# A change to a kernel

A Trainium2 kernel in Tile for eight cores. Each change is traced through the code before it is run; then its result is given, and at the end why.

## The inputs

From the reference program:

~~~python
D_MODEL = 1024
BATCH = 1
SEQ = 512
DEPTH = 1
GRID_W = 64
CTX_LEN = 256
N_MIXERS = 2
EPS = 1e-6
GLA_HEADS = 4
GLA_KDIM = D_MODEL // 2
GLA_VDIM = D_MODEL
GLA_KHEAD = GLA_KDIM // GLA_HEADS
GLA_VHEAD = GLA_VDIM // GLA_HEADS
GLA_GATE_RANK = 16
GLA_GATE_NORM = 16.0
GLA_CHUNK = 64
POOL_WINDOWS = (2, 4, 8, 16)
POOL_GROUP = D_MODEL // len(POOL_WINDOWS)
N_EXPERTS = 16
N_EXPERT_GROUPS = 4
EXPERTS_PER_GROUP = N_EXPERTS // N_EXPERT_GROUPS
TOP_K = 2
D_EXPERT = D_MODEL // 2
kernel_name = 'hybrid_gla_pool_moe_prefix_dit'
_drawn_inputs = setup_float32
def setup_float32(seed: int = 0) -> dict:
    key = jax.random.key(0)
    ks = jax.random.split(key, 24)
    n_gla = len(range(0, DEPTH, N_MIXERS))
    n_pool = len(range(1, DEPTH, N_MIXERS))
    f32 = jnp.float32
    def nrm(k, shape, fan):
        return jax.random.normal(k, shape, f32) * (fan ** -0.5)
    def rnd(k, shape, s):
        return jax.random.normal(k, shape, f32) * s
    return {
        'x': rnd(ks[0], (BATCH, SEQ, D_MODEL), 1.0),
        'c': rnd(ks[1], (BATCH, D_MODEL), 1.0),
        'ctx': rnd(ks[2], (BATCH, CTX_LEN, D_MODEL), 1.0),
        'c_ctx': rnd(ks[3], (D_MODEL,), 1.0),
        'norm1_g': 1.0 + rnd(ks[4], (DEPTH, D_MODEL), 0.02),
        'norm2_g': 1.0 + rnd(ks[5], (DEPTH, D_MODEL), 0.02),
        'w_mod': 0.5 * nrm(ks[6], (DEPTH, D_MODEL, 6 * D_MODEL), D_MODEL),
        'b_mod': rnd(ks[7], (DEPTH, 6 * D_MODEL), 0.02),
        'gla_w_in': nrm(ks[8], (n_gla, D_MODEL, 2 * GLA_KDIM + 2 * GLA_VDIM), D_MODEL),
        'gla_w_gate_a': nrm(ks[9], (n_gla, 2, D_MODEL, GLA_GATE_RANK), D_MODEL),
        'gla_w_gate_b': nrm(ks[10], (n_gla, 2, GLA_GATE_RANK, GLA_KDIM), GLA_GATE_RANK),
        'gla_b_gate': rnd(ks[11], (n_gla, 2, GLA_KDIM), 0.1),
        'gla_norm_g': 1.0 + rnd(ks[12], (n_gla, GLA_VHEAD), 0.02),
        'gla_w_out': nrm(ks[13], (n_gla, GLA_VDIM, D_MODEL), GLA_VDIM),
        'pool_w': nrm(ks[14], (n_pool, len(POOL_WINDOWS), POOL_GROUP, POOL_GROUP), POOL_GROUP),
        'pool_b': rnd(ks[15], (n_pool, len(POOL_WINDOWS), POOL_GROUP), 0.02),
        'pool_scale': 1.0 + rnd(ks[16], (n_pool, D_MODEL), 0.1),
        'w_router': nrm(ks[17], (D_MODEL, N_EXPERTS), D_MODEL),
        'b_router': rnd(ks[18], (N_EXPERTS,), 0.01),
        'w_gate_e': nrm(ks[19], (DEPTH, N_EXPERTS, D_MODEL, D_EXPERT), D_MODEL),
        'w_up_e': nrm(ks[20], (DEPTH, N_EXPERTS, D_MODEL, D_EXPERT), D_MODEL),
        'w_down_e': nrm(ks[21], (DEPTH, N_EXPERTS, D_EXPERT, D_MODEL), D_EXPERT),
        'final_g': 1.0 + rnd(ks[22], (D_MODEL,), 0.02),
    }
def setup_float32(seed=0):
    import zlib
    import numpy as np
    out = dict(_drawn_inputs(seed))
    spreads = {}
    factors = {'c_ctx': 2.894,
     'norm1_g': 3.648,
     'gla_b_gate': 3.54,
     'gla_norm_g': 18.005,
     'final_g': 7.833,
     'norm2_g': 8.0,
     'b_router': 6.634}
    for name, (base, spread) in spreads.items():
        noise = np.random.default_rng([zlib.crc32(name.encode()), seed]).standard_normal(out[name].shape)
        drawn = base * np.exp(spread * noise) if base else spread * noise
        out[name] = jnp.asarray(drawn.astype(out[name].dtype))
    for name, factor in factors.items():
        out[name] = (out[name] * factor).astype(out[name].dtype)
    return out
def setup_inputs():
    return {k: jnp.asarray(v).astype(jnp.bfloat16) for k, v in setup_float32(0).items()}
~~~

## The kernel

This version passes the check below. Parts that the changes do not touch are left out, as marked.

~~~python
import contextlib
import ml_dtypes
import numpy as np
import concourse.bass as bass
from concourse import mybir
F32 = mybir.dt.float32
BF = mybir.dt.bfloat16
U8 = mybir.dt.uint8
I32 = mybir.dt.int32
AF = mybir.ActivationFunctionType
OP = mybir.AluOpType
AX = mybir.AxisListType
ET = mybir.EngineType
GROUPS = [list(range(8))]
EPS = 1e-6
W8 = ("core_a", "core_b", "hbm")
def input_shard_spec():
    return {"w_mod": (None, W8, None), "c": (None, W8), "c_ctx": (W8,)}
def kernel(tc, ins, outs):
    nc = tc.nc
    V, A, P, T, S = nc.vector, nc.scalar, nc.gpsimd, nc.tensor, nc.sync
    out = outs[0]
    with contextlib.ExitStack() as stack:
# ... lines 24 to 29 left out
        def st(shape, dt, name, tag=None):
            return cur[0].tile(shape, dt, name=name, tag=tag or name)
        def et(shape, dt, name, tag=None):
            return early.tile(shape, dt, name=name, tag=tag or name)
        def bank(dt=F32):
            return ps.tile([128, 512] if dt == F32 else [128, 1024], dt, name="bank", tag="bank")
        def block(*outs_):
            cc = blocks.enter_context(
                tc.collective(replica_groups=GROUPS, shared_outs=list(outs_), sems=len(outs_))
            )
            sems = list(cc.sems)
            def send(dst, src, kw):
                r = sems.pop(0)
                n = cc.remote_dma_broadcast_einops(dst, src, remote_sem=r, **kw)
                return lambda: cc.wait_inc(r, n, acquire=[dst])
            return send
        def exchange(*moves):
            send = block(*[m[0] for m in moves])
            for w in [send(*m) for m in moves]:
                w()
            blocks.close()
        blocks = contextlib.ExitStack()
        AG = dict(repeat="R p f -> S p R f")
        A2A = dict(rearrange="R p S f -> S p R f")
        vc = st([128, 2], BF, "vc")
        S.dma_start(out=vc[:, 0:1], in_=ins["c"][0, :].rearrange("(p o) -> p o", o=1))
        A.dma_start(out=vc[:, 1:2], in_=ins["c_ctx"][:].rearrange("(p o) -> p o", o=1))
        wm = st([128, 6144], BF, "wm")
        S.dma_start(out=wm[:, 0:2048], in_=ins["w_mod"][0, :, 0:2048])
        edram = nc.inline_tensor(np.eye(128, dtype=np.float32), name="keye")
        idf_t = st([128, 128], F32, "idf")
        A.dma_start(out=idf_t[:], in_=edram[:, :])
# ... lines 62 to 64 left out
        A.dma_start(out=vb[0:48, :], in_=ins["b_mod"][0, :].rearrange("(k p) -> k p", p=128))
        A.dma_start(out=vb[48:56, :], in_=ins["norm1_g"][0, :].rearrange("(k p) -> k p", p=128))
        A.dma_start(out=vb[56:64, :], in_=ins["norm2_g"][0, :].rearrange("(k p) -> k p", p=128))
        xt = et([128, 6, 1024], BF, "xt")
        S.dma_start(out=xt[:, 2:4, :], in_=ins["x"][0, 0:256, :].rearrange("(t p) d -> p t d", p=128))
        S.dma_start(out=xt[:, 4:6, :], in_=ins["x"][0, 256:512, :].rearrange("(t p) d -> p t d", p=128))
        wcat = et([128, 8, 416], BF, "wcat")
        win = ins["gla_w_in"][0]
        for z in range(2):
            S.dma_start(
                out=wcat[:, :, 16 * z : 16 * z + 16],
                in_=ins["gla_w_gate_a"][0, z].rearrange("(k p) c -> p k c", p=128),
            )
        pid = S.partition_id()
        hd = pid // 2
        half = pid % 2
        onesf_t = st([128, 128], F32, "onesf")
        P.memset(onesf_t[:], 1.0)
        onesf = onesf_t[:]
        idb = st([128, 128], BF, "idb")
        epsb = st([128, 1], F32, "epsb")
        P.memset(epsb[:], EPS)
        oneb = st([128, 1], F32, "oneb")
        P.memset(oneb[:], 1.0)
        wz = st([128, 512], BF, "wz")
        P.memset(wz[:], 0.0)
        def warm(n):
            p = bank()
            for _ in range(n):
                T.matmul(p[:], lhsT=wz[:, 0:128], rhs=wz[:], start=True, stop=True)
        def rsq(o, i, n, scale):
            tmp = st(list(i.shape), F32, n)
            A.activation(tmp[:], i, AF.Ln, bias=epsb[0 : i.shape[0], :], scale=scale)
            A.activation(o, tmp[:], AF.Exp, scale=-0.5)
        cs = st([128, 2], F32, "cs")
        cm = st([128, 2], F32, "cm")
        V.tensor_scalar(cm[:], vc[:], -40.0, None, op0=OP.max)
        A.activation(cs[:], cm[:], AF.Exp, scale=-1.0)
        V.tensor_scalar(cs[:], cs[:], 1.0, None, op0=OP.add)
        V.reciprocal(cs[:], cs[:])
        V.tensor_tensor(cs[:], cs[:], cm[:], OP.mult)
        sc = st([128, 2, 2], BF, "sc")
        V.tensor_copy(sc[:, :, 0], cs[:])
        V.tensor_tensor(sc[:, :, 1], cs[:], sc[:, :, 0], OP.subtract)
        V.tensor_copy(idb[:], idf)
        warm(7)
        pm = bank()
        for b in range(16):
            T.matmul(
# ... lines 114 to 119 left out
        mine1 = st([128, 32], F32, "mine1")
        V.tensor_reduce(mine1[:], pm[:, 0:64].rearrange("p (f h) -> p f h", h=2), axis=AX.X, op=OP.add)
        every1 = st([128, 9, 32], F32, "every1")
        exchange((every1[:, 0:8, :], mine1[:], AG))
        xT = et([128, 8, 768], BF, "xT")
        ssq = st([128, 6], F32, "ssq")
        junk = st([128, 1024], BF, "junk")
        rst = st([128, 6], F32, "rst")
        def xtrans(t):
            pt = bank(dt=BF)
            for k in range(8):
                T.transpose(pt[:, 128 * k : 128 * k + 128], xt[:, t, 128 * k : 128 * k + 128], idb[:])
            return pt
        def xevac(t, pt, e=None):
            o, i = xT[:, :, 128 * t : 128 * t + 128], pt[:].rearrange("p (k c) -> p k c", k=8)
            if e is A:
                A.copy(o, i)
            else:
                V.tensor_copy(o, i)
        def xsq(t):
            A.activation(junk[:], xt[:, t, :], AF.Square, accum_out=ssq[:, t : t + 1])
        warm(2)
        xsq(2)
        xsq(3)
        pts = {t: xtrans(t) for t in (2, 3)}
        xevac(2, pts[2])
        xevac(3, pts[3])
        pv = bank(dt=BF)
        T.transpose(pv[:, 0:64], vb[:], idb[0:64, 0:64])
        vbt = st([128, 64], F32, "vbt")
        pts.update({t: xtrans(t) for t in (4, 5)})
        V.tensor_copy(vbt[:], pv[:, 0:64])
        V.tensor_copy(
            every1[:, 8, :].rearrange("p (b v) -> p b v", v=2), vbt[:, 0:16].unsqueeze(2).to_broadcast([128, 16, 2])
        )
        xevac(4, pts[4])
# ... lines 156 to 160 left out
        S.dma_start(out=gatew[:], in_=mine1[0:1, 0:1])
        S.dma_start(out=wcat[:, :, 32:160], in_=win[:, bass.ds(hd * 128 + 512, 128)].rearrange("(k p) c -> p k c", p=128))
        S.dma_start(out=xt[:, 0:2, :], in_=ins["ctx"][0].rearrange("(t p) d -> p t d", p=128))
        S.dma_start(out=wcat[:, :, 288:416], in_=win[:, bass.ds(hd * 128, 128)].rearrange("(k p) c -> p k c", p=128))
        S.dma_start(out=wcat[:, :, 160:288], in_=win[:, bass.ds(pid * 128 + 1024, 128)].rearrange("(k p) c -> p k c", p=128))
# ... lines 166 to 173 left out
        S.dma_start(out=vb2[0:2, :], in_=ins["gla_b_gate"][0, :, bass.ds(hd * 128, 128)])
        S.dma_start(out=vb2[2:4, :], in_=ins["gla_norm_g"][0].rearrange("(k p) -> k p", p=128))
# ... lines 176 to 180 left out
        S.dma_start(out=selb[:], in_=sbd[:, :])
        tri = (np.arange(128)[None, :] >= np.arange(128)[:, None]).astype(np.float32)
        mdram = nc.inline_tensor(np.concatenate([tri, tri.T], 1).astype(np.uint8), name="kmask")
        msk = st([128, 2, 128], U8, "msk")
        S.dma_start(out=msk[:], in_=mdram[:, :].rearrange("p (a b) -> p a b", a=2))
        wr = st([128, 8, 1024], BF, "wr")
        S.dma_start(out=wr[:], in_=win[:, 2048:3072].rearrange("(k p) c -> p k c", p=128))
        S.dma_start(out=wm[:, 2048:6144], in_=ins["w_mod"][0, :, 2048:6144])
        wo = st([128, 8, 1024], BF, "wo")
        S.dma_start(out=wo[:], in_=ins["gla_w_out"][0].rearrange("(k p) c -> p k c", p=128))
        wrt = st([128, 8, 16], BF, "wrt")
        S.dma_start(out=wrt[:], in_=ins["w_router"].rearrange("(k p) c -> p k c", p=128))
        brt = st([64, 16], BF, "brt")
        S.dma_start(out=brt[:], in_=ins["b_router"][:].partition_broadcast(64))
# ... lines 195 to 202 left out
        S.dma_start(out=dcb[:], in_=ddram[bass.ds(pid, 1)].rearrange("o a b -> (o a) b"))
        tdram = nc.inline_tensor(np.tile((-4.8e-7 * np.arange(16)).astype(np.float32), (64, 1)), name="ktie")
        tie = st([64, 16], F32, "tie")
        S.dma_start(out=tie[:], in_=tdram[:, :])
        brp = st([64, 16], F32, "brp")
        P.tensor_tensor(brp[:], brt[:], tie[:], OP.add)
        fgr = st([128, 128], BF, "fgr")
        S.dma_start(out=fgr[:], in_=ins["final_g"][bass.ds(pid * 128, 128)].partition_broadcast(128))
        w1 = st([128, 4, 8, 256], BF, "w1")
        w3 = st([128, 4, 8, 256], BF, "w3")
        for g in range(4):
            for w, nm in ((w1, "w_gate_e"), (w3, "w_up_e")):
                S.dma_start(
                    out=w[:, g],
                    in_=ins[nm][0, bass.ds(hd + 4 * g, 1), :, bass.ds(half * 256, 256)].rearrange(
                        "o (k p) c -> p (o k) c", p=128
                    ),
                )
        w2 = st([128, 4, 2, 1024], BF, "w2")
        rsq(rst[:, 2:6], ssq[:, 2:6], "rq0", 1.0 / 1024)
        red1 = st([128, 2, 8, 2], F32, "red1")
        V.tensor_reduce(
            red1[:].rearrange("p j k v -> p (j k v)"), every1[:].rearrange("p r f -> p f r"), axis=AX.X, op=OP.add
        )
        ma = st([128, 8, 2], F32, "ma")
        V.scalar_tensor_tensor(
            ma[:], red1[:, 1], 1.0, vbt[:, 48:56].unsqueeze(2).to_broadcast([128, 8, 2]), op0=OP.add, op1=OP.mult
        )
        sh = red1[:, 0]
        gw = [et([128, 8, 2, 2, 16], BF, f"gw{s}") for s in range(2)]
        for s in range(2):
            gt_ = et([128, 8, 32], F32, f"gt{s}")
            g4 = gt_[:].rearrange("p k (z r) -> p k z r", z=2)
            hv = (slice(0, 4), slice(4, 8)) if s == 0 else (slice(0, 8),)
            for v in hv:
                V.tensor_tensor(gt_[:, v], wcat[:, v, 0:32], ma[:, v, s : s + 1].to_broadcast([128, v.stop - v.start, 32]), OP.mult)
            for v in hv:
                V.tensor_copy(gw[s][:, v, :, 0, :], g4[:, v])
            for v in hv:
                V.tensor_tensor(gw[s][:, v, :, 1, :], g4[:, v], gw[s][:, v, :, 0, :], OP.subtract)
        shb = st([128, 8, 2, 2], BF, "shb")
        V.tensor_copy(shb[:, :, :, 0], sh)
        V.tensor_tensor(shb[:, :, :, 1], sh, shb[:, :, :, 0], OP.subtract)
        gz = et([128, 8, 2, 2, 16], BF, "gz")
        P.memset(gz[:], 0.0)
# ... lines 248 to 250 left out
        def rsplit(a, b):
            V.tensor_copy(rhl[:, 0, a:b], rst[:, a:b])
            V.tensor_tensor(rhl[:, 1, a:b], rst[:, a:b], rhl[:, 0, a:b], OP.subtract)
        plo, prb = {}, {}
        def zlow(s, t0, n):
            p = plo.get(s) or bank()
            for k in range(8):
                T.matmul(
                    p[0:64, 0:n],
                    lhsT=gw[s][:, k].rearrange("p z h r -> p (z h r)"),
                    rhs=xT[:, k, t0 : t0 + n],
                    start=(k == 0),
                    stop=(k == 7),
                )
            plo[s] = p
# ... lines 266 to 280 left out
        def modhi(s, a, b, ks=range(8)):
            for k in ks:
                A.activation(wh[s][:, k, a:b], wcat[:, k, 32 + a : 32 + b], AF.Copy, scale=ma[:, k, s : s + 1])
        def modlo(s, a, b, k0=0, k1=8):
            for k in range(k0, k1):
                V.scalar_tensor_tensor(
                    wl[s][:, k, a:b],
                    wcat[:, k, 32 + a : 32 + b],
                    ma[:, k, s : s + 1],
                    wh[s][:, k, a:b],
                    op0=OP.mult,
                    op1=OP.subtract,
                )
        def proj_T(cols, s, t0, n, p=None, ks=range(8)):
            p = p or bank()
            for k in ks:
                for i, w in enumerate((wh[s], wl[s])):
                    T.matmul(
                        p[:, 0:n],
                        lhsT=w[:, k, cols : cols + 128],
                        rhs=xT[:, k, t0 : t0 + n],
                        start=(k == 0 and i == 0),
                        stop=(k == 7 and i == 1),
                    )
            return p
        LAT, CTX = (0, 256, 512), (1, 0, 256)
# ... lines 307 to 314 left out
            T.matmul(
                pb[0:64, 8:12],
                lhsT=gz[:, k].rearrange("p z h r -> p (z h r)"),
                rhs=shb[:, k].rearrange("p a b -> p (a b)"),
                start=(k == 0),
                stop=(k == 7),
            )
        blt = st([64, 4], F32, "blt")
        V.tensor_copy(blt[:], pb[0:64, 8:12])
        blo = st([64, 2], F32, "blo")
        bl2 = blt[:].rearrange("p (v h) -> p v h", h=2)
        V.tensor_tensor(blo[:], bl2[:, :, 0], bl2[:, :, 1], OP.add)
        ptc = [xtrans(0), xtrans(1)]
        xsq(0)
        xsq(1)
        rsq(rst[:, 0:2], ssq[:, 0:2], "rq1", 1.0 / 1024)
        P.tensor_tensor(wh[1][:], wcat[:, :, 32:288], ma[:, :, 1:2].to_broadcast([128, 8, 256]), OP.mult)
        prb[1], plo[1], pk_lat = bank(), bank(), bank()
        proj_T(0, *LAT, p=pk_lat)
        low = et([64, 768], F32, "low")
        lT = et([64, 2, 768], BF, "lT")
        def low1(s, t0, n):
            a, b = t0, t0 + n
            V.tensor_tensor(low[:, a:b], plo[s][0:64, 0:n], rbc[0:64, a:b], OP.mult)
        def low2(s, t0, n):
            a, b = t0, t0 + n
            A.activation(lT[:, 0, a:b], low[:, a:b], AF.Identity, bias=blo[:, s : s + 1])
        def low3(s, t0, n):
            a, b = t0, t0 + n
            V.scalar_tensor_tensor(
                lT[:, 1, a:b], low[:, a:b], blo[:, s : s + 1], lT[:, 0, a:b], op0=OP.add, op1=OP.subtract
            )
        low1(*LAT)
# ... lines 348 to 366 left out
        nbg = st([128, 2], F32, "nbg")
        V.tensor_scalar(nbg[:], vbt2[:, 0:2], -1.0, None, op0=OP.mult)
        pb2 = bank()
        for i, a in enumerate((32, 288)):
# ... lines 371 to 401 left out
        gatez(0, 256, (0, 512))
        gx = et([128, 4, 768], F32, "gx", "xt")
        sp = [gx[:, d] for d in range(2)]
        mz = [gx[:, 2 + d] for d in range(2)]
        def logsig(d):
            for d_, o, n, pz in pzs:
                if d_ == d:
                    A.activation(sp[d][:, o : o + n], pz[:, 0:n], AF.Abs, bias=vbt2[:, d : d + 1])
                    A.activation(mz[d][:, o : o + n], pz[:, 0:n], AF.Relu, bias=nbg[:, d : d + 1], scale=-1.0)
            A.activation(sp[d], sp[d], AF.Exp, scale=-1.0)
            A.activation(sp[d], sp[d], AF.Ln, bias=oneb[:])
        logsig(0)
        pq_lat = proj_T(256, *LAT)
# ... lines 415 to 425 left out
        P.tensor_tensor(wtmp[:], wcat[:, :, 160:288], ma[:, :, 1:2].to_broadcast([128, 8, 128]), OP.mult)
        P.tensor_tensor(wl[1][:, :, 128:256], wtmp[:], wh[1][:, :, 128:256], OP.subtract)
        ppid = P.partition_id()
        own = bass.ds(ppid * 64 + 256, 64)
# ... lines 430 to 439 left out
        P.tensor_copy(hh[:], ho[:])
        P.tensor_tensor(hl[:], ho[:], hh[:], OP.subtract)
        cus, refs, dds, Es = {}, {}, {}, {}
        def gate_scan(d):
            cu = et([128, 769], F32, f"cu{d}")
            P.memset(cu[:, 0:1], 0.0)
            V.tensor_tensor_scan(cu[:, 1:769], mz[d], sp[d], 0.0, op0=OP.add, op1=OP.add)
            cv = cu[:, 1:769] if d == 0 else cu[:, 0:768]
            cus[d] = cv.rearrange("p (c t) -> p c t", t=128)
            ref = st([128, 6], F32, f"ref{d}")
            V.tensor_copy(ref[:], cus[d][:, :, 63] if d == 0 else cus[d][:, :, 64])
            refs[d] = ref
        def gate_rel(d, eng):
            eng.tensor_tensor(
                mz[d].rearrange("p (c t) -> p c t", t=128),
                cus[d],
                refs[d][:].unsqueeze(2).to_broadcast([128, 6, 128]),
                OP.subtract,
            )
            dd = st([128, 5], F32, f"dd{d}")
            eng.tensor_tensor(dd[:], refs[d][:, 1:6], refs[d][:, 0:5], OP.subtract)
            dds[d] = dd
        def gate_clamp(d):
            V.tensor_scalar(mz[d], mz[d], 1280.0, -1280.0, op0=OP.min, op1=OP.max)
        def gate_exp(d):
            m, l = mz[d], sp[d]
            sg = -1.0 / 16 if d == 0 else 1.0 / 16
            la, lb = (256, 768) if d == 0 else (0, 512)
            E = et([128, 512], F32, f"E{d}")
            A.activation(l, m, AF.Exp, scale=-sg)
            A.activation(E[:], m[:, la:lb], AF.Exp, scale=sg)
            A.activation(dds[d][:], dds[d][:], AF.Exp, scale=-1.0 / 16)
            Es[d] = E
        def gate_lat(d):
            E, l = Es[d], sp[d]
            ll = 256 if d == 0 else 0
            V.scalar_tensor_tensor(
                l[:, ll : ll + 512], kr[:, 256:768], bkq[:, 0, 0:1], l[:, ll : ll + 512], op0=OP.add, op1=OP.mult
            )
            V.scalar_tensor_tensor(E[:], qr[:], bkq[:, 1, 0:1], E[:], op0=OP.add, op1=OP.mult)
        def gate_ctx(d):
            cl = 0 if d == 0 else 512
            V.scalar_tensor_tensor(
                sp[d][:, cl : cl + 256], kr[:, 0:256], bkq[:, 0, 1:2], sp[d][:, cl : cl + 256], op0=OP.add, op1=OP.mult
            )
        va = et([128, 6, 128], F32, "va")
        bvb = st([128, 2, 128], F32, "bvb")
        def vmm(p, i, t):
            s = 1 if t < 2 else 0
            for k in range(8):
                for j, w in enumerate((wh[s], wl[s])):
                    T.matmul(
                        p[:, 128 * i : 128 * i + 128],
                        lhsT=xT[:, k, 128 * t : 128 * t + 128],
                        rhs=w[:, k, 128:256],
                        start=(k == 0 and j == 0),
                        stop=(k == 7 and j == 1),
                    )
        def vevac(p, i, t):
            V.scalar_tensor_tensor(
                va[:, t, :],
                p[:, 128 * i : 128 * i + 128],
                rst[:, t : t + 1],
                bvb[:, 1 if t < 2 else 0, :],
                op0=OP.mult,
                op1=OP.add,
            )
# ... lines 507 to 521 left out
        def blk(p):
            return p[:, 0:256].rearrange("p (k t) -> p k t", k=4)
# ... lines 524 to 561 left out
        def scores(d):
            l0 = 256 if d == 0 else 0
            psc = bank()
            for c in range(4):
# ... lines 566 to 575 left out
        def ktrans(d):
            ch = [0, 1, 2, 3, 4] if d == 0 else [5, 4, 3, 2, 1]
            kt = kts[d]
            pk0 = bank()
            p4 = p5[:, 128 * d : 128 * d + 128]
            for i, c in enumerate(ch):
                dst = pk0[:, 128 * i : 128 * i + 128] if i < 4 else p4
                T.transpose(dst, sp[d][:, 128 * c : 128 * c + 128], idf)
            A.copy(kt[:, 0:4, :], pk0[:].rearrange("p (c t) -> p c t", c=4))
            A.copy(kt[:, 4, :], p4)
        def states(d):
            va_idx = [0, 1, 2, 3, 4] if d == 0 else [1, 0, 5, 4, 3]
            pkv = bank()
            kvp = []
            for i in range(5):
                dst = pkv[:, 128 * i : 128 * i + 128] if i < 4 else p5[:, 256 + 128 * d : 384 + 128 * d]
                T.matmul(dst, lhsT=kts[d][:, i, :], rhs=va[:, va_idx[i], 0:128], start=True, stop=True)
                kvp.append(dst)
            U = et([128, 5, 128], F32, f"U{d}", f"cu{d}")
            dd = dds[d]
            dcol = [0, 1, 2, 3, 4] if d == 0 else [4, 3, 2, 1, 0]
            V.tensor_copy(U[:, 0, :], kvp[0])
            for i in range(1, 5):
                V.scalar_tensor_tensor(
                    U[:, i, :], U[:, i - 1, :], dd[:, dcol[i - 1] : dcol[i - 1] + 1], kvp[i], op0=OP.mult, op1=OP.add
                )
                A.activation(Ss[d][:, i - 1, :], U[:, i, :], AF.Copy, scale=dd[:, dcol[i] : dcol[i] + 1])
        p5 = bank()
        scores(0)
# ... lines 605 to 610 left out
        for d in range(2):
            for c in range(4):
                T.matmul(
                    po[:, 128 * c : 128 * c + 128], lhsT=va[:, 2 + c, 0:128], rhs=sco[d][:, c, :], start=(d == 0 and c == 0), stop=False
                )
        for d in range(2):
            for i in range(4):
                c = i if d == 0 else 3 - i
                T.matmul(
                    po[:, 128 * c : 128 * c + 128],
                    lhsT=Ss[d][:, i, :],
                    rhs=Es[d][:, 128 * c : 128 * c + 128],
                    start=False,
                    stop=(d == 1 and i == 3),
                )
        osb = et([128, 512], F32, "osb", "qr")
        osc = float(128 ** -0.5)
        A.activation(osb[:], po[:], AF.Copy, scale=osc)
        oall = st([128, 8, 64], F32, "oall")
        every2 = st([128, 9, 32], F32, "every2")
        send = block(oall[:], every2[:, 0:8, :])
        send(oall[:], osb[:], dict(rearrange="R e (S t) -> S e R t"))()
        V.tensor_copy(every2[:, 8, :], vbt[:, 16:48])
        early_cm.__exit__(None, None, None)
        cur[0] = stack.enter_context(tc.sbuf_pool(name="late", bufs=1, reuse_waits="tile"))
        late = cur[0]
        pr = [bank(), bank()]
        rmm = mmd(pr, wr, [(h, b, k) for bs in (range(0, 4), range(4, 8)) for h in (hh, hl) for b in bs for k in range(8)])
        for m in rmm[0:96]:
            m()
        rr = st([128, 8, 64], F32, "rr")
        sr = st([128, 8, 64], F32, "sr")
        og = st([128, 8, 64], F32, "og")
        osq = st([128, 8, 64], F32, "osq")
        HV = (slice(0, 4), slice(4, 8))
        def sigm(v):
            A.activation(sr[:, v], rr[:, v], AF.Exp, scale=-1.0)
            A.activation(sr[:, v], sr[:, v], AF.Ln, bias=oneb[:])
            A.activation(sr[:, v], sr[:, v], AF.Exp, scale=-1.0)
        V.tensor_scalar(rr[:, HV[0]], blk(pr[0]), -40.0, None, op0=OP.max)
        A.activation(osq[:], oall[:], AF.Square)
        sigm(HV[0])
        oav = oall[:].rearrange("p (h v) t -> p h v t", v=2)
        ogv = og[:].rearrange("p (h v) t -> p h v t", v=2)
        for v in range(2):
            V.tensor_scalar(ogv[:, :, v, :], oav[:, :, v, :], vbt2[:, 2 + v : 3 + v], None, op0=OP.mult)
        V.tensor_tensor(og[:, HV[0]], og[:, HV[0]], rr[:, HV[0]], OP.mult)
        pss = bank()
        oqv = osq[:].rearrange("p (h v) t -> p h v t", v=2)
        for v in range(2):
            T.matmul(pss[:, 0:256].rearrange("p (h t) -> p h t", h=4), lhsT=onesf, rhs=oqv[:, :, v, :], start=(v == 0), stop=(v == 1))
        rsn = st([128, 256], F32, "rsn")
        rsq(rsn[:], pss[:, 0:256], "rqn", 1.0 / 256)
        for m in rmm[96:128]:
            m()
        pm2 = bank()
        for b in range(16, 48):
            T.matmul(
                pm2[:, 2 * b - 32 : 2 * b - 30],
                lhsT=wm[:, 128 * b : 128 * b + 128],
                rhs=sc[:, 0, :],
                start=True,
                stop=True,
            )
        mine2 = st([128, 32], F32, "mine2")
        rsnb = rsn[:].rearrange("p (h t) -> p h t", h=4).unsqueeze(2).to_broadcast([128, 4, 2, 64])
        gt = st([128, 8, 64], F32, "gt")
        gh = st([128, 8, 64], BF, "gth")
        gl = st([128, 8, 64], BF, "gtl")
        for i, v in enumerate(HV):
# ... lines 681 to 685 left out
            if i == 0:
                V.tensor_scalar(rr[:, HV[1]], blk(pr[1]), -40.0, None, op0=OP.max)
                sigm(HV[1])
                V.tensor_reduce(mine2[:], pm2[:, 0:64].rearrange("p (f h) -> p f h", h=2), axis=AX.X, op=OP.add)
                send(every2[:, 0:8, :], mine2[:], AG)()
                blocks.close()
                gatew2 = st([1, 1], F32, "gatew2")
                S.dma_start(out=gatew2[:], in_=mine2[0:1, 0:1])
                for g in range(4):
# ... lines 695 to 699 left out
                    )
            V.tensor_tensor(gl[:, v], gt[:, v], gh[:, v], OP.subtract)
        red2 = st([128, 4, 8], F32, "red2")
        V.tensor_reduce(red2[:].rearrange("p j k -> p (j k)"), every2[:].rearrange("p r f -> p f r"), axis=AX.X, op=OP.add)
        a2 = st([128, 8], F32, "a2")
        V.scalar_tensor_tensor(a2[:], red2[:, 2], 1.0, vbt[:, 56:64], op0=OP.add, op1=OP.mult)
        s2b = st([128, 8, 2], BF, "s2b")
        V.tensor_copy(s2b[:, :, 0], red2[:, 1])
        V.tensor_tensor(s2b[:, :, 1], red2[:, 1], s2b[:, :, 0], OP.subtract)
        shp = st([128, 1], F32, "shp")
        P.tensor_copy(shp[:], red2[:, 1, bass.ds(ppid, 1)])
        py = [bank(), bank()]
# ... lines 712 to 717 left out
            m()
        py = [blk(p) for p in py]
        x1 = st([128, 8, 64], F32, "x1")
        t1 = st([128, 8, 64], F32, "t1")
        t1h = st([128, 8, 64], BF, "t1h")
        t1l = st([128, 8, 64], BF, "t1l")
        sq = st([128, 8, 64], F32, "sq2")
        abv = [a2[:, v].unsqueeze(2).to_broadcast([128, 4, 64]) for v in HV]
        def scaled(i):
            v = HV[i]
            V.tensor_tensor(x1[:, v], py[i], red2[:, 0, v].unsqueeze(2).to_broadcast([128, 4, 64]), OP.mult)
        def added(i):
            v = HV[i]
            V.tensor_tensor(x1[:, v], x1[:, v], xoT[:, v], OP.add)
            P.tensor_tensor(t1[:, v], x1[:, v], abv[i], OP.mult)
            A.activation(sq[:, v], x1[:, v], AF.Square)
        scaled(0)
        added(0)
        scaled(1)
        V.tensor_tensor(t1h[:, HV[0]], x1[:, HV[0]], abv[0], OP.mult)
        added(1)
        V.tensor_tensor(t1h[:, HV[1]], x1[:, HV[1]], abv[1], OP.mult)
        for v in HV:
            V.tensor_tensor(t1l[:, v], t1[:, v], t1h[:, v], OP.subtract)
        x1p = st([128, 8, 128], BF, "x1p")
        P.memset(x1p[:], 0.0)
        P.tensor_copy(x1p[:, :, bass.ds((ppid % 2) * 64, 64)], x1[:])
        pl, pls, plc = bank(), bank(), bank()
        for k in range(8):
            for i in range(2):
                T.matmul(
                    plc[0:64, 0:16],
                    lhsT=s2b[:, k, i : i + 1].to_broadcast([128, 64]),
                    rhs=wrt[:, k, :],
                    start=(k == 0 and i == 0),
                    stop=(k == 7 and i == 1),
                )
        pt2 = [bank(dt=BF), bank(dt=BF)]
        for v in HV:
            for k in range(v.start, v.stop):
                T.matmul(pls[0:64, 0:1], lhsT=sq[:, k, :], rhs=onesf[:, 0:1], start=(k == 0), stop=(k == 7))
            for k in range(v.start, v.stop):
                T.matmul(pl[0:64, 0:16], lhsT=t1h[:, k, :], rhs=wrt[:, k, :], start=(k == 0), stop=False)
            if v.start == 0:
                warm(2)
        for k in range(8):
            T.matmul(pl[0:64, 0:16], lhsT=t1l[:, k, :], rhs=wrt[:, k, :], start=False, stop=(k == 7))
        for k in range(8):
            T.transpose(pt2[k // 4][0:64, 128 * (k % 4) : 128 * (k % 4) + 128], t1h[:, k, :], idb[:])
        cE = st([64, 16], F32, "cE")
        V.tensor_copy(cE[:], plc[0:64, 0:16])
        r2 = st([64, 1], F32, "r2")
        rsq(r2[:], pls[0:64, 0:1], "n2q", 1.0 / 1024)
        hsend = st([64, 8, 128], BF, "hsend")
        pt2 = [p[0:64, 0:512].rearrange("p (k c) -> p k c", k=4) for p in pt2]
        gl_ = st([64, 24], BF, "gl_")
        P.memset(gl_[:], 0.0)
        sg_ = st([64, 16], F32, "sg_")
        V.scalar_tensor_tensor(sg_[:], pl[0:64, 0:16], r2[:], cE[:], op0=OP.mult, op1=OP.add)
        V.tensor_scalar(sg_[:], sg_[:], -80.0, None, op0=OP.max)
        A.activation(sg_[:], sg_[:], AF.Exp, scale=-1.0)
        A.activation(hsend[:, 0:4], pt2[0], AF.Copy, scale=r2[:])
        A.activation(hsend[:, 4:8], pt2[1], AF.Copy, scale=r2[:])
        A.preload_act_table_set("silu_and_others")
        V.tensor_scalar(sg_[:], sg_[:], 1.0, None, op0=OP.add)
        V.reciprocal(sg_[:], sg_[:])
        se = st([64, 16], F32, "se")
        V.tensor_tensor(se[:], sg_[:], brp[:], OP.add)
# ... lines 786 to 790 left out
        gsc = st([64, 4], F32, "gsc")
        V.tensor_reduce(gsc[:], pr6[:], axis=AX.X, op=OP.max)
        gb = st([64, 1], F32, "gb")
        V.tensor_reduce(gb[:], gsc[:], axis=AX.X, op=OP.max)
        V.tensor_scalar(gl_[:, 0:4], gsc[:], gb[:], None, op0=OP.is_ge)
        m1 = st([64, 4], F32, "m1")
        V.tensor_reduce(m1[:], s4, axis=AX.X, op=OP.max)
        e1 = st([64, 4, 4], F32, "e1")
        b4 = lambda ap: ap.unsqueeze(2).to_broadcast([64, 4, 4])
        V.tensor_tensor(e1[:], s4, b4(m1[:]), OP.is_equal)
        V.scalar_tensor_tensor(e1[:], e1[:], -100.0, s4, op0=OP.mult, op1=OP.add)
        m2 = st([64, 4], F32, "m2")
        V.tensor_reduce(m2[:], e1[:], axis=AX.X, op=OP.max)
        hx = st([64, 8, 128], BF, "hx")
        galo = st([64, 8, 4], BF, "galo")
        galt = st([64, 8, 16], BF, "galt")
        hs = [st([128, 8, 258], BF, f"hs{h}") for h in range(2)]
        x1r = st([128, 8, 128], BF, "x1r")
        send = block(hx[:], galo[:], galt[:], hs[0][:], hs[1][:], x1r[:])
        send(hx[:], hsend[:], A2A)()
        send(galo[:], gl_[:, 0:4], AG)()
        V.tensor_tensor(e1[:], s4, b4(m2[:]), OP.is_ge)
        ga = st([64, 16], F32, "ga")
# ... lines 814 to 821 left out
        G = galo[:]
# ... lines 823 to 836 left out
        V.scalar_tensor_tensor(
            ga[:], sg_[:], 1.0, e1[:].rearrange("p g e -> p (g e)"), op0=OP.mult, op1=OP.mult, accum_out=gs[:]
        )
        sl = st([64, 2, 4, 4], F32, "sl")
# ... lines 841 to 846 left out
        V.reciprocal(gs[:], gs[:])
        cnt = st([1, 2, 4], I32, "cnt")
        V.tensor_tensor(sl[:], sl[:], G.rearrange("p (h r) g -> p h r g", h=2), OP.mult)
        V.tensor_scalar(gl_[:, 8:24], ga[:], gs[:], None, op0=OP.mult)
        slot = st([64, 8], F32, "slot")
        V.tensor_reduce(slot[:], sl[:].rearrange("p h r g -> p (h r) g"), axis=AX.X, op=OP.add)
        send(galt[:], gl_[:, 8:24], AG)()
        Pt = st([64, 8, 256], BF, "Pt")
        hsm = st([128, 2, 258], BF, "hsm")
# ... lines 856 to 858 left out
        for h in range(2):
            ph = bank()
            if h:
                V.tensor_scalar(cnt[:, :, 0:2], inc[0:1, :, 4:9:4], 1.0, None, op0=OP.add)
                V.tensor_scalar(cnt[:, :, 2:4], inc[0:1, :, 8:13:4], -1.0, 257.0, op0=OP.mult, op1=OP.add)
            for r in range(4):
                R = 4 * h + r
                V.tensor_scalar(Pt[:, R, :], dcb[:, 128:384], slot[:, R : R + 1], None, op0=OP.is_equal)
                T.matmul(ph[:, 0:256], lhsT=hx[:, R, :], rhs=Pt[:, R, :], start=(r == 0), stop=(r == 3))
            if h:
                warm(2)
            A.activation(hsm[:, h, 1:257], ph[:, 0:256], AF.Identity, bias=shp[:])
            if h == 0:
                send(hs[0][:], hsm[:, 0, :], AG)()
        send(hs[1][:], hsm[:, 1, :], AG)()
        send(x1r[:], xsend[:], A2A)()
        blocks.close()
        gsel = st([64, 8, 16], F32, "gsel")
        V.tensor_tensor(gsel[:], galt[:], dcb[:, 384:400].unsqueeze(1).to_broadcast([64, 8, 16]), OP.mult)
        ghd = st([64, 8], F32, "ghd")
        V.tensor_reduce(ghd[:], gsel[:], axis=AX.X, op=OP.add)
        ghb = st([64, 8], BF, "ghb")
        V.tensor_copy(ghb[:], ghd[:])
# ... lines 882 to 900 left out
        for h in range(2):
            T.move_shape(regs[h], [[(1 if g < 2 else -1, vals[4 * h + g])] for g in range(4)])
        def span(ap, h, g):
            return (ap if g < 2 else ap[:, 257::-1]).shape_from_register(regs[h][g])
        hid = st([128, 2, 2, 258], BF, "hid")
        obs = st([128, 2, 8, 256], BF, "obs")
        rb = st([128, 2, 8, 256], BF, "rb")
        def up(h, f):
            pa, pb_ = bank(), bank()
            for p, w in ((pa, w1), (pb_, w3)):
                for g in (1, 2, 0, 3):
                    for k in range(8):
                        T.matmul(
                            span(p[:, 0:258], h, g),
                            lhsT=w[:, g, k, 128 * f : 128 * f + 128],
                            rhs=span(hs[h][:, k, :], h, g),
                            start=(k == 0),
                            stop=(k == 7),
                        )
            sa = late.tile([128, 258], BF, name="sa", tag="sa", bufs=2)
            A.activation(sa[:], pa[:, 0:258], AF.Silu)
            tb = late.tile([128, 258], BF, name="tb", tag="tb", bufs=2)
            V.tensor_tensor(tb[:], pb_[:, 0:258], gbc[:, h, :], OP.mult)
            V.tensor_tensor(hid[:, h, f, :], tb[:], sa[:], OP.mult)
        def down(h, bs):
            for b in bs:
                p = bank()
                for g in (1, 2, 0, 3):
                    for f in range(2):
                        T.matmul(
                            span(p[:, 0:258], h, g),
                            lhsT=w2[:, g, f, 128 * b : 128 * b + 128],
                            rhs=span(hid[:, h, f, :], h, g),
                            start=(f == 0),
                            stop=(f == 1),
                        )
                g2 = red2[:, 3, b : b + 1]
                if b % 2:
                    V.tensor_scalar(obs[:, h, b, :], p[:, 1:257], g2, None, op0=OP.mult)
                else:
                    A.activation(obs[:, h, b, :], p[:, 1:257], AF.Copy, scale=g2)
        fs = st([128, 2, 2, 128], BF, "fs")
        xs = st([128, 2, 260], BF, "xs")
        fall = st([128, 2, 8, 260], BF, "fall")
        ssq2 = st([128, 2, 2], F32, "ssq2")
        ssf = st([128, 2, 2], F32, "ssf")
        rf = st([128, 2, 2], F32, "rf")
        fo = sb.tile([128, 8, 8, 128], BF, name="fo", tag="wr")
        def sumranks(h):
            for c in range(2):
                pf = bank()
                for r in range(8):
                    T.matmul(
                        pf[:, 0:128],
                        lhsT=rb[:, h, r, 128 * c : 128 * c + 128],
                        rhs=idb[:],
                        start=(r == 0),
                        stop=(r == 7),
                    )
                if c:
                    A.copy(fs[:, h, c], pf[:, 0:128])
                else:
                    V.tensor_copy(fs[:, h, c], pf[:, 0:128])
        def residual(h):
            pu = [bank(), bank()]
            for i in range(2):
                for j in range(2):
                    T.matmul(pu[i][:, 0:128], lhsT=idb[:], rhs=x1r[:, 4 * h + 2 * i + j, :], start=(j == 0), stop=False)
            return pu
        def unsort(h, pu):
            for c in range(2):
                for i in range(2):
                    T.matmul(
                        pu[i][:, 0:128],
                        lhsT=Ps[:, c, 4 * h + 2 * i : 4 * h + 2 * i + 2, :].rearrange("p r t -> p (r t)"),
                        rhs=fs[:, h, c, :],
                        start=False,
                        stop=(c == 1),
                    )
            for i in range(2):
                A.activation(junkA[:], pu[i][:, 0:128], AF.Square, accum_out=ssq2[:, h, i : i + 1])
                V.tensor_tensor(xs[:, h, 128 - 128 * i : 256 - 128 * i], pu[1 - i][:, 0:128], fgr[:], OP.mult)
            V.tensor_copy(xs[:, h, 256:258], ssq2[:, h])
            V.tensor_tensor(xs[:, h, 258:260], ssq2[:, h], xs[:, h, 256:258], OP.subtract)
        def finish(h):
            V.tensor_reduce(
                ssf[:, h], fall[:, h, :, 256:260].rearrange("p s (i r) -> p r s i", i=2), axis=AX.XY, op=OP.add
            )
            rsq(rf[:, h], ssf[:, h], f"rqf{h}", 1.0 / 1024)
            for i, q in ((0, S), (1, A)):
                o = fo[:, 2 * h + i]
                x_ = fall[:, h, :, 128 * i : 128 * i + 128]
                sc1 = rf[:, h, i : i + 1]
                if i:
                    A.activation(o[:, 0:3], x_[:, 0:3], AF.Copy, scale=sc1)
                    V.tensor_scalar(o[:, 3:8], x_[:, 3:8], sc1, None, op0=OP.mult)
                else:
                    V.tensor_scalar(o, x_, sc1, None, op0=OP.mult)
                a = 256 * h + 128 * i
                q.dma_start(out=out[0, a : a + 128, :], in_=o.rearrange("p s d -> p (s d)"))
        junkA = st([128, 128], BF, "junkA")
        up(0, 0)
        up(0, 1)
        send = block(rb[:, 0], fall[:, 0], rb[:, 1], fall[:, 1])
        up(1, 0)
        pp = bank(dt=BF)
        for c in range(2):
            for R in range(8):
                o = (8 * c + R) * 64
                T.transpose(pp[:, o : o + 64], Pt[:, R, 128 * c : 128 * c + 128], idb[0:64, 0:64])
        Ps = st([128, 2, 8, 64], BF, "Ps")
        V.tensor_copy(Ps[:], pp[:].rearrange("p (c r t) -> p c r t", r=8, c=2))
        down(0, range(8))
        send(rb[:, 0], obs[:, 0], A2A)()
        up(1, 1)
        A.preload_act_table_set("natural_log_exp_and_others")
        sumranks(0)
        down(1, range(0, 3))
        unsort(0, residual(0))
        send(fall[:, 0], xs[:, 0], AG)()
        down(1, range(3, 8))
        send(rb[:, 1], obs[:, 1], A2A)()
        warm(6)
        finish(0)
        pu1 = residual(1)
        sumranks(1)
        unsort(1, pu1)
        send(fall[:, 1], xs[:, 1], AG)()
        blocks.close()
        finish(1)
~~~

## The check

Each version is built for the chip and then run in the instruction-level simulator with its race detector on. The run must end, and the outputs must be finite and agree with the reference within bounds. A version can fail by a data race, a semaphore race, a deadlock, NaN or inf, wrong values, a read of memory that it has not written, or a refusal by the build. The simulator fills memory that was never written with NaN and refuses most reads of bytes that still belong to an earlier tile. Tile gives a tile its slot at its first write; tiles of one tag take their slots in the order in which the code first writes them, while other ready work may be reordered; a deadlock over slots is found when the kernel is built. The race detector takes semaphore waits and drains, with what follows from them, as order. Queue order serves between TensorE's matmuls and transposes, except in the row-tile case below; on another engine it does not order a compute instruction's write after an earlier compute instruction's read, whatever the distance. It also counts as data races, when nothing orders them, two engines on one PSUM bank and 32-partition quadrant, reads included; two matmuls from different row tiles of one tiling mode into one bank and quadrant; and two Pool instructions in which different Q7 cores both read or both write the same 16 partitions, the cores being counted from each operand's start partition. A wait on an engine's compute instruction covers its earlier compute instructions. Most reads of SBUF or PSUM bytes last written under another tensor's name are refused, padding included.

## Change 1, to the kernel above

~~~diff
--- before.py
+++ after.py
@@ -82,8 +82,6 @@
         P.memset(onesf_t[:], 1.0)
         onesf = onesf_t[:]
         idb = st([128, 128], BF, "idb")
-        epsb = st([128, 1], F32, "epsb")
-        P.memset(epsb[:], EPS)
         oneb = st([128, 1], F32, "oneb")
         P.memset(oneb[:], 1.0)
         wz = st([128, 512], BF, "wz")
@@ -92,10 +90,13 @@
             p = bank()
             for _ in range(n):
                 T.matmul(p[:], lhsT=wz[:, 0:128], rhs=wz[:], start=True, stop=True)
-        def rsq(o, i, n, scale):
-            tmp = st(list(i.shape), F32, n)
-            A.activation(tmp[:], i, AF.Ln, bias=epsb[0 : i.shape[0], :], scale=scale)
-            A.activation(o, tmp[:], AF.Exp, scale=-0.5)
+        epsb = st([128, 1], F32, "epsb")
+        P.memset(epsb[:], EPS)
+        mhalf = st([128, 4], F32, "mhalf")
+        P.memset(mhalf[:], -0.5)
+        def rsq(o, i):
+            V.tensor_scalar(o, i, EPS, None, op0=OP.add)
+            P.tensor_tensor(o, o, mhalf[0:i.shape[0], 0:i.shape[1]], OP.pow)
         cs = st([128, 2], F32, "cs")
         cm = st([128, 2], F32, "cm")
         V.tensor_scalar(cm[:], vc[:], -40.0, None, op0=OP.max)
@@ -137,7 +138,7 @@
             else:
                 V.tensor_copy(o, i)
         def xsq(t):
-            A.activation(junk[:], xt[:, t, :], AF.Square, accum_out=ssq[:, t : t + 1])
+            A.activation(junk[:], xt[:, t, :], AF.Square, scale=1.0 / 32, accum_out=ssq[:, t : t + 1])
         warm(2)
         xsq(2)
         xsq(3)
@@ -219,7 +220,7 @@
                     ),
                 )
         w2 = st([128, 4, 2, 1024], BF, "w2")
-        rsq(rst[:, 2:6], ssq[:, 2:6], "rq0", 1.0 / 1024)
+        rsq(rst[:, 2:6], ssq[:, 2:6])
         red1 = st([128, 2, 8, 2], F32, "red1")
         V.tensor_reduce(
             red1[:].rearrange("p j k v -> p (j k v)"), every1[:].rearrange("p r f -> p f r"), axis=AX.X, op=OP.add
@@ -327,7 +328,7 @@
         ptc = [xtrans(0), xtrans(1)]
         xsq(0)
         xsq(1)
-        rsq(rst[:, 0:2], ssq[:, 0:2], "rq1", 1.0 / 1024)
+        rsq(rst[:, 0:2], ssq[:, 0:2])
         P.tensor_tensor(wh[1][:], wcat[:, :, 32:288], ma[:, :, 1:2].to_broadcast([128, 8, 256]), OP.mult)
         prb[1], plo[1], pk_lat = bank(), bank(), bank()
         proj_T(0, *LAT, p=pk_lat)
@@ -648,7 +649,7 @@
             A.activation(sr[:, v], sr[:, v], AF.Ln, bias=oneb[:])
             A.activation(sr[:, v], sr[:, v], AF.Exp, scale=-1.0)
         V.tensor_scalar(rr[:, HV[0]], blk(pr[0]), -40.0, None, op0=OP.max)
-        A.activation(osq[:], oall[:], AF.Square)
+        A.activation(osq[:], oall[:], AF.Square, scale=1.0 / 16)
         sigm(HV[0])
         oav = oall[:].rearrange("p (h v) t -> p h v t", v=2)
         ogv = og[:].rearrange("p (h v) t -> p h v t", v=2)
@@ -660,7 +661,9 @@
         for v in range(2):
             T.matmul(pss[:, 0:256].rearrange("p (h t) -> p h t", h=4), lhsT=onesf, rhs=oqv[:, :, v, :], start=(v == 0), stop=(v == 1))
         rsn = st([128, 256], F32, "rsn")
-        rsq(rsn[:], pss[:, 0:256], "rqn", 1.0 / 256)
+        rst_ = st([128, 256], F32, "rst_")
+        A.activation(rst_[:], pss[:, 0:256], AF.Ln, bias=epsb[:])
+        A.activation(rsn[:], rst_[:], AF.Exp, scale=-0.5)
         for m in rmm[96:128]:
             m()
         pm2 = bank()
@@ -730,7 +733,7 @@
             v = HV[i]
             V.tensor_tensor(x1[:, v], x1[:, v], xoT[:, v], OP.add)
             P.tensor_tensor(t1[:, v], x1[:, v], abv[i], OP.mult)
-            A.activation(sq[:, v], x1[:, v], AF.Square)
+            A.activation(sq[:, v], x1[:, v], AF.Square, scale=1.0 / 32)
         scaled(0)
         added(0)
         scaled(1)
@@ -767,7 +770,7 @@
         cE = st([64, 16], F32, "cE")
         V.tensor_copy(cE[:], plc[0:64, 0:16])
         r2 = st([64, 1], F32, "r2")
-        rsq(r2[:], pls[0:64, 0:1], "n2q", 1.0 / 1024)
+        rsq(r2[:], pls[0:64, 0:1])
         hsend = st([64, 8, 128], BF, "hsend")
         pt2 = [p[0:64, 0:512].rearrange("p (k c) -> p k c", k=4) for p in pt2]
         gl_ = st([64, 24], BF, "gl_")
@@ -935,14 +938,16 @@
                             stop=(f == 1),
                         )
                 g2 = red2[:, 3, b : b + 1]
-                if b % 2:
+                if h and b == 7:
+                    A.activation(obs[:, h, b, 0:112], p[:, 1:113], AF.Copy, scale=g2)
+                    V.tensor_scalar(obs[:, h, b, 112:256], p[:, 113:257], g2, None, op0=OP.mult)
+                elif b % 2:
                     V.tensor_scalar(obs[:, h, b, :], p[:, 1:257], g2, None, op0=OP.mult)
                 else:
                     A.activation(obs[:, h, b, :], p[:, 1:257], AF.Copy, scale=g2)
         fs = st([128, 2, 2, 128], BF, "fs")
         xs = st([128, 2, 260], BF, "xs")
         fall = st([128, 2, 8, 260], BF, "fall")
-        ssq2 = st([128, 2, 2], F32, "ssq2")
         ssf = st([128, 2, 2], F32, "ssf")
         rf = st([128, 2, 2], F32, "rf")
         fo = sb.tile([128, 8, 8, 128], BF, name="fo", tag="wr")
@@ -978,26 +983,21 @@
                         stop=(c == 1),
                     )
             for i in range(2):
-                A.activation(junkA[:], pu[i][:, 0:128], AF.Square, accum_out=ssq2[:, h, i : i + 1])
+                A.activation(junkA[:], pu[i][:, 0:128], AF.Square, scale=1.0 / 32, accum_out=xs[:, h, 256:260].bitcast(F32)[:, i : i + 1])
                 V.tensor_tensor(xs[:, h, 128 - 128 * i : 256 - 128 * i], pu[1 - i][:, 0:128], fgr[:], OP.mult)
-            V.tensor_copy(xs[:, h, 256:258], ssq2[:, h])
-            V.tensor_tensor(xs[:, h, 258:260], ssq2[:, h], xs[:, h, 256:258], OP.subtract)
         def finish(h):
             V.tensor_reduce(
-                ssf[:, h], fall[:, h, :, 256:260].rearrange("p s (i r) -> p r s i", i=2), axis=AX.XY, op=OP.add
-            )
-            rsq(rf[:, h], ssf[:, h], f"rqf{h}", 1.0 / 1024)
-            for i, q in ((0, S), (1, A)):
-                o = fo[:, 2 * h + i]
-                x_ = fall[:, h, :, 128 * i : 128 * i + 128]
-                sc1 = rf[:, h, i : i + 1]
-                if i:
-                    A.activation(o[:, 0:3], x_[:, 0:3], AF.Copy, scale=sc1)
-                    V.tensor_scalar(o[:, 3:8], x_[:, 3:8], sc1, None, op0=OP.mult)
-                else:
-                    V.tensor_scalar(o, x_, sc1, None, op0=OP.mult)
-                a = 256 * h + 128 * i
-                q.dma_start(out=out[0, a : a + 128, :], in_=o.rearrange("p s d -> p (s d)"))
+                ssf[:, h], fall[:, h, :, 256:260].bitcast(F32).rearrange("p s i -> p i s"), axis=AX.X, op=OP.add
+            )
+            rsq(rf[:, h], ssf[:, h])
+            for i in range(2):
+                for c in (0, 4):
+                    o = fo[:, 2 * h + i, c : c + 4]
+                    V.tensor_scalar(o, fall[:, h, c : c + 4, 128 * i : 128 * i + 128], rf[:, h, i : i + 1], None, op0=OP.mult)
+                    t = 256 * h + 128 * i
+                    (A if c else S).dma_start(
+                        out=out[0, t : t + 128, 128 * c : 128 * c + 512], in_=o.rearrange("p s d -> p (s d)")
+                    )
         junkA = st([128, 128], BF, "junkA")
         up(0, 0)
         up(0, 1)
@@ -1017,7 +1017,7 @@
         sumranks(0)
         down(1, range(0, 3))
         unsort(0, residual(0))
-        send(fall[:, 0], xs[:, 0], AG)()
+        send(fall[:, 0].bitcast(I32), xs[:, 0].bitcast(I32), AG)()
         down(1, range(3, 8))
         send(rb[:, 1], obs[:, 1], A2A)()
         warm(6)
@@ -1025,6 +1025,6 @@
         pu1 = residual(1)
         sumranks(1)
         unsort(1, pu1)
-        send(fall[:, 1], xs[:, 1], AG)()
+        send(fall[:, 1].bitcast(I32), xs[:, 1].bitcast(I32), AG)()
         blocks.close()
         finish(1)
~~~

### Trace

1. Hunks in diff order.
 - `epsb` moves below `warm`; `mhalf` [128,4] F32 is added. `rsq(o, i)` becomes a Vector add of EPS plus a Pool `pow`, in place on `o`.
 - `xsq`: `scale=1.0 / 32`.
 - Calls on `rst[:, 2:6]` and `rst[:, 0:2]` lose name and scale.
 - `osq`: `scale=1.0 / 16`; `rsn` gets an inline Ln/Exp with new `rst_` [128,256].
 - `sq`: scale 1/32; `r2` uses the new `rsq` on PSUM `pls[0:64, 0:1]`.
 - `down`: h=1, b=7 split between Scalar and Vector.
 - `ssq2` removed; `accum_out` goes to a F32 view of `xs[:, h, 256:260]`.
 - `finish`: F32 reduce, four half-row scalings, four stores per h.
 - Both `fall` sends go through I32 views.

2. `rsq` operands. `mhalf[0:i.shape[0], 0:i.shape[1]]` gives [128,4], [128,2], [64,1] and, for `ssf[:, h]`, [128,2]. The widest is 4, which equals the tile. Writer of `mhalf`: `P.memset(mhalf[:], -0.5)`, traced before any `rsq`. `epsb` now has one reader among the printed lines, the `rsn` Ln, far later.

3. Does Pool touch PSUM? For `r2` the input is `pls`, a bank. The instruction reading it is `V.tensor_scalar(o, i, EPS, ...)`; the Pool instruction reads only `o` and `mhalf`, both SBUF. The Trainium skill (PSUM page) bars GpSimd from PSUM and lets VectorE read it, and this respects both. Whether Pool's two-tensor operation accepts `pow` the Trainium skill does not say; the operands are plain fp32 with equal shapes and start partition 0. This remains a small open risk of refusal.

4. Ordering of `rsq`. Vector writes `o`, Pool reads and rewrites `o`, then Vector or Scalar reads it (`rsplit`, `hsend` scale, `sg_`, `finish`). The Trainium skill (GPSIMD page) warns that consecutive Pool instructions are no barrier between Q7 cores. Here `mhalf`, `o` and the output all start at partition 0, so core k reads and writes only 16k..16k+15 in both the memset and the `pow`. Tile supplies the cross-engine waits from the traced accesses, including Pool's write before `A.activation(hsend..., scale=r2[:])`. No differing cores share a partition group.

5. Could the Pool queue close a cycle? Before the first `pow` stands `P.tensor_tensor(brp[:], brt[:], tie[:], OP.add)`, which waits for the loads of `brt` and `tie` on the Sync queue. The printed loads ahead of these depend on inputs and `mine1` at most, none on `rst`. The wait therefore ends. At `r2`, earlier Pool work is `x1p` and `gl_`-like preparation from `x1`, not from `r2`. In `finish`, `ssf` follows the receive and the `pow` follows it, after the Vector add of EPS. No cycle appears.

6. Scales. Square computes (x/32)² = x²/1024, so `ssq` is already the mean over 1024 columns; both `rst` calls then add EPS and take -0.5. `osq` gives x²/256, summed over 2×128 rows by `onesf`; `Ln(pss + eps)` and `Exp(-0.5·)` give the same value as before. `sq` gives x²/1024, summed over 8×128 by the eight `pls` matmuls. Is any scaled buffer read elsewhere in print? `osq` feeds only `oqv`, `sq` only `pls`, `ssq` only the two calls. No factor is lost or doubled.

7. `down` at (h,b) = (1,7): Scalar writes columns 0:112 from p 1:113, Vector writes 112:256 from p 113:257; 112+144 = 256, no gap and no overlap. Both read one bank, and reads by two engines collide on hardware according to the Trainium skill's PSUM page. Are they ordered? Both go to the same tile `p`, and Tile serialises two engines on a same-bank pair within a tensor, so one read waits for the other. At (1,6) Scalar alone runs, at (0,7) Vector alone. The bank is released after both readers, and neither needs a later bank, so no slot cycle arises.

8. The F32 view of `xs`. A row per partition is 2×260 bf16. For h=0 the tail begins at byte 512, for h=1 at 520+512 = 1032; both divide by 4. Four bf16 elements are two F32, and i=0, i=1 write bytes 0–3 and 4–7 of the tail. Columns 0:256 are written by Vector: i=0 fills 128:256 from `pu[1]`, i=1 fills 0:128 from `pu[0]`. All 520 bytes are written before the send. The accumulator output is F32, so no low-precision accumulation.

9. The deleted lines: `V.tensor_copy(xs[:, h, 256:258], ssq2[:, h])` and the subtract into `xs[:, h, 258:260]` were the old source of the tail. Does the send now wait for Scalar's accumulator writes? The send reads `xs[:, 0].bitcast(I32)`, a view of the same tile covering the tail, so both Scalar writes and both Vector writes are in its dependencies. A cast of an access pattern keeps the tensor and its name; nothing printed gives it another.

10. Send shapes. `fall[:, 0]` is [128,8,260] bf16, as I32 [128,8,130]; `xs[:, 0]` as I32 is [128,130]. `repeat="R p f -> S p R f"` fits f=130. Row pitch 520 bytes and the h=1 start at 8×520 = 4160 are 4-byte multiples. Block outs remain `fall[:, 0]` and `fall[:, 1]`, the same bytes; four sends still pop four semaphores. `acquire=[dst]` covers the same memory through the view. Both sides use I32, so no cast is required and raw bits travel; half-words that would read as bf16 NaN are never interpreted.

11. `finish`. `fall[:, h, :, 256:260].bitcast(F32)` is [128,8,2], start (2080h+256)·2 bytes, step 520 bytes. Rearranged to `p i s` and reduced over X it yields [128,2] = `ssf[:, h]`: for each token half i, the sum over eight ranks, each a column block of 128. The total is mean(x²), as `rsq` now expects.

12. Stores. For h=0,i=0: c=0 scales ranks 0..3 into `fo[:, 0, 0:4]` and stores rows 0:128, columns 0:512; c=4 gives columns 512:1024. Middle trip h=0,i=1: rows 128:256. Last h=1,i=1,c=4: `fo[:, 3, 4:8]`, rows 384:512. Every output element is stored once, and each store reads only its own half. `fo` still first writes the `wr` slot in `finish(0)`, by Vector, after the `rmm` readers of `wr`; its 16384 bytes equal those of `wr`.

13. Activation tables: the Ln/Exp in `r2` and `finish` vanish, and the preload calls remain. Square, Copy and Exp need a set loaded before them that has them; a spare preload changes no value. Space: `mhalf` is 16 bytes of data, while `rq0`, `rq1`, `n2q`, `rqf0`, `rqf1` and `ssq2` go; `rst_` replaces `rqn` at equal size.

14. Weighing. No access is left unwritten or unordered, and each scale matches its consumer. The riskiest new access is the F32 accumulator tail in bf16 `xs`, carried as I32; it is closed by the 4-byte offsets and by `send(fall[:, 1].bitcast(I32), xs[:, 1].bitcast(I32), AG)()` reading the whole row. The remaining doubt is the builder's acceptance of `OP.pow` on Pool. The forecast is a pass.

Verdict before the run: it passes the check (chance of passing: 84 in 100).

### Result

The version passed the check.

## Why change 1 passed

A near version produced NaN or inf:

~~~text
concourse.bass_interp.WorkerFailure: Worker process crashed during simulation: 1 (exit code 1), 2 (exit code 1), 3 (exit code 1), 4 (exit code 1), 5 (exit code 1), 6 (exit code 1), 7 (exit code 1)
Worker 1 raised bass_rust.NonfiniteError: xs_1418 has 1 nan elements, 0.0030048076923076925%
(The other workers' errors are in this exception's `raised`, and on stderr.)
~~~

From that version to this one:

~~~diff
--- before.py
+++ after.py
@@ -1018,5 +1018,5 @@
         down(1, range(0, 3))
         unsort(0, residual(0))
-        send(fall[:, 0], xs[:, 0], AG)()
+        send(fall[:, 0].bitcast(I32), xs[:, 0].bitcast(I32), AG)()
         down(1, range(3, 8))
         send(rb[:, 1], obs[:, 1], A2A)()
@@ -1026,5 +1026,5 @@
         sumranks(1)
         unsort(1, pu1)
-        send(fall[:, 1], xs[:, 1], AG)()
+        send(fall[:, 1].bitcast(I32), xs[:, 1].bitcast(I32), AG)()
         blocks.close()
         finish(1)
~~~

The easiest place to break is the tail of `xs`. `accum_out=xs[:, h, 256:260].bitcast(F32)[:, i : i + 1]` packs two fp32 sums into four bf16 columns. Their bits are raw halves; a low half read as bf16 can have an all-ones exponent and a non-zero fraction, which is a NaN although the fp32 sum is finite.

What keeps it right is `send(fall[:, 0].bitcast(I32), xs[:, 0].bitcast(I32), AG)()` and its twin for `fall[:, 1]`: the row travels as 130 integer words, and `finish` reads it back with `fall[:, h, :, 256:260].bitcast(F32)`.

The near version sent `xs[:, 0]` and `xs[:, 1]` as bf16. Its message, "xs_1418 has 1 nan elements, 0.0030048076923076925%", is one element in 33280. That is 128 × 260, one half of `xs` counted in bf16, so the send's source was tested under that dtype. Only the two send lines differ, so the NaN is likely one low half of a sum; the message names neither column nor half.

The deciding rule, that the simulator tests an operand for finiteness in the dtype it is accessed as, comes from the message and the two runs. On a chip (not run) a same-dtype copy would likely carry the bits unchanged.

The trace in hindsight. The forecast was right. Step 10 decided it: "half-words that would read as bf16 NaN are never interpreted", tied to both sides being I32. Step 8 supplied the 4-byte offsets, 512 and 1032.

Step 5 has false words: "At `r2`, earlier Pool work is `x1p` and `gl_`-like preparation from `x1`". The line `P.memset(gl_[:], 0.0)` is written after the `rsq` call for `r2`, and it is a constant fill that takes nothing from `x1`. The step's conclusion stands, since the printed Pool work from `x1` ahead of that call, `t1` and the copy into `x1p`, does not read `r2`.

The pass settles the open doubt of steps 3 and 14: the build accepts `OP.pow` on Pool. Step 5 rested on printed Pool lines while some are left out.

To carry over. When fp32 values are packed into a bf16 tile, check the dtype under which every later instruction, sends included, accesses those bytes: the simulator here rejected a bf16 send whose half-words read as NaN.
